# A change to a kernel

A Trainium2 kernel in Tile. Each change is traced through the code before it is run; then its result is given, and at the end why.

## The reference

~~~python
import numpy as np
def setup_inputs():
    batch, seq_len, vocab = 8, 1024, 8192
    logits = np.random.randn(batch, seq_len, vocab).astype(np.float32)
    labels = np.random.randint(0, vocab, (batch, seq_len)).astype(np.int32)
    return {
        "logits": logits,
        "labels": labels,
    }
def reference(logits: np.ndarray, labels: np.ndarray) -> np.ndarray:
    logits_max = np.max(logits, axis=-1, keepdims=True)
    exp_logits = np.exp(logits - logits_max)
    softmax = exp_logits / np.sum(exp_logits, axis=-1, keepdims=True)
    batch, seq_len, vocab = logits.shape
    one_hot = np.zeros_like(logits)
    batch_idx = np.arange(batch)[:, None]
    seq_idx = np.arange(seq_len)[None, :]
    one_hot[batch_idx, seq_idx, labels] = 1.0
    return (softmax - one_hot).astype(np.float32)
import numpy as _np_drawn
_drawn = setup_inputs
def setup_inputs():
    _np_drawn.random.seed(115843249)
    return _drawn()
~~~

## The kernel

This version passes the check below.

~~~python
from contextlib import ExitStack
import concourse.bass as bass
import concourse.tile as tile
from concourse import mybir
from concourse._compat import with_exitstack
P = 128
G = 2
SLOTS = 3
R = SLOTS * G
WIDE = [0 < b < SLOTS for b in range(32)]
LAST = 4
@with_exitstack
def kernel_body(
    ctx: ExitStack,
    tc: tile.TileContext,
    logits: bass.AP,
    labels: bass.AP,
    out: bass.AP,
):
    nc = tc.nc
    fp32 = mybir.dt.float32
    i32 = mybir.dt.int32
    i16 = mybir.dt.int16
    Act = mybir.ActivationFunctionType
    Alu = mybir.AluOpType
    x_nv = logits.flatten_outer_dims()
    o_nv = out.flatten_outer_dims()
    N, V = x_nv.shape
    T = N // P
    B = T // G
    lab_bp = labels.rearrange("a b -> (a b)").rearrange("(b q) -> b q", q=G * P)
    x_b = x_nv.rearrange("(b p j) v -> b p j v", p=P, j=G)
    o_b = o_nv.rearrange("(b p j) v -> b p j v", p=P, j=G)
    const = ctx.enter_context(tc.tile_pool(name="const", bufs=1))
    psum = ctx.enter_context(tc.tile_pool(name="psum", bufs=1, space=bass.MemoryType.PSUM))
    X = const.tile([P, SLOTS, G, V], fp32)
    lab_raw = const.tile([B, G * P], labels.dtype)
    lab_f = const.tile([B, G, P], fp32)
    ident = const.tile([B, B], fp32)
    lab = const.tile([P, G, B], fp32)
    m, s, r = (const.tile([P, T], fp32, name=n) for n in ("m", "s", "r"))
    iota = psum.tile([P, V], i16)
    lab_ps = iota[:].bitcast(fp32)[:, :T].rearrange("p (j b) -> p j b", j=G)
    with tc.tile_critical():
        sem = tc.alloc_semaphore
        got = [[sem(f"got{i}{q}") for q in range(2)] for i in range(SLOTS)]
        put = [[sem(f"put{i}{q}") for q in range(2)] for i in range(SLOTS)]
        lab_got, dve, pe, pool = (sem(n) for n in ("lab_got", "dve", "pe", "pool"))
        count = {}
        def run(engine, waits, counter, method, **operands):
            for w in waits[:-1]:
                engine.wait_ge(*w)
            instruction = getattr(engine, method)(**operands)
            for w in waits[-1:]:
                instruction._wait_ge(*w)
            step = 16 if method == "dma_start" else 1
            instruction.then_inc(counter, step)
            count[counter.name] = count.get(counter.name, 0) + step
            return counter, count[counter.name]
        w_raw = run(nc.scalar, [], lab_got, "dma_start", out=lab_raw[:], in_=lab_bp)
        w = run(nc.gpsimd, [], pool, "memset", ap=ident[:], constant=0.0)
        w_ident = run(
            nc.gpsimd, [w], pool, "affine_select",
            out=ident[:], in_=ident[:], compare_op=Alu.not_equal, fill=1.0,
            base=0, pattern=[[-1, B]], channel_multiplier=1,
        )
        made = X[:, SLOTS - 1, G - 1, :].bitcast(i16)[:, :V]
        w_made = run(
            nc.gpsimd, [], pool, "iota", out=made, pattern=[[1, V]], base=0, channel_multiplier=0
        )
        step = mybir.dt.size(labels.dtype) // 4
        lab32 = lab_raw[:].bitcast(i32).rearrange("b (p j s) -> b j p s", j=G, s=step)
        w_lab = run(nc.vector, [w_raw], dve, "tensor_copy", out=lab_f[:], in_=lab32[:, :, :, 0])
        for j in range(G):
            w = run(
                nc.tensor, [w_ident, w_lab], pe, "transpose",
                out=lab_ps[:, j, :], in_=lab_f[:, j, :], identity=ident[:],
            )
        w_turned = run(nc.vector, [w], dve, "tensor_copy", out=lab[:], in_=lab_ps)
        w_iota = run(
            nc.vector, [w_turned, w_made], dve, "tensor_scalar",
            out=iota[:].bitcast(i32), in0=made.bitcast(i32), scalar1=0, scalar2=None, op0=Alu.bitwise_or,
        )
        def per_parity(name):
            return [sem(f"{name}{j}") for j in range(G)]
        max_of, exp_of, inv_of, scl_of, sub_of = map(per_parity, ("max", "exp", "inv", "scl", "sub"))
        def slot(k):
            return X[:, k // G, k % G, :]
        def column(a, k):
            return a[:, k : k + 1]
        def load(t):
            b, j = divmod(t, G)
            k = t % R
            after = [(put[k // G][q], t // R * 16) for q in range(G)] if t >= R else []
            if WIDE[b] and j == 0:
                after = after or [w_iota] * (b == SLOTS - 1)
                run(nc.sync, after, got[k // G][0], "dma_start", out=X[:, k // G], in_=x_b[b])
                nc.sync.sem_inc(got[k // G][1], 16)
            elif not WIDE[b]:
                run(
                    nc.sync, after[j : j + 1], got[k // G][j], "dma_start",
                    out=slot(k), in_=x_b[b, :, j, :],
                )
        def row_max(k, n):
            run(
                nc.vector, [(got[k // G][k % G], n)], max_of[k % G], "tensor_reduce",
                out=column(m, k), in_=slot(k), axis=mybir.AxisListType.X, op=Alu.max, negate=True,
            )
        def row_exp(k, n):
            run(
                nc.scalar, [(max_of[k % G], n)], exp_of[k % G], "activation", out=slot(k),
                in_=slot(k), func=Act.Exp, bias=column(m, k), scale=1.0, accum_out=column(s, k),
            )
        def invert(k, n):
            run(
                nc.vector, [(exp_of[k % G], n)], inv_of[k % G], "reciprocal",
                out=column(r, k), in_=column(s, k),
            )
        def row_scale(k, n, c=slice(0, V)):
            run(
                nc.scalar, [(inv_of[k % G], n)], scl_of[k % G], "activation", out=slot(k)[:, c],
                in_=slot(k)[:, c], func=Act.Copy, bias=0.0, scale=column(r, k),
            )
        def subtract(k, n, label, c=slice(0, V)):
            run(
                nc.vector, [(scl_of[k % G], n)], sub_of[k % G], "scalar_tensor_tensor",
                out=slot(k)[:, c], in0=iota[:, c], scalar=label, in1=slot(k)[:, c],
                op0=Alu.is_equal, op1=Alu.subtract, reverse1=True,
            )
        def store(k, n, target, c=slice(0, V)):
            run(
                nc.scalar, [(sub_of[k % G], n)], put[k // G][k % G], "dma_start",
                out=target[:, c], in_=slot(k)[:, c],
            )
        def counter(engine, first):
            reg = engine.alloc_register(f"from{first}")
            engine.reg_mov(reg, first)
            return reg
        ROUNDS = T // R
        for t in range(T):
            load(t)
        row_max(0, 16)
        row_exp(0, 1)
        done = [counter(nc.vector, q + 1) for q in range(SLOTS)]
        landed = counter(nc.vector, 16)
        with nc.vector.Fori(0, ROUNDS * SLOTS, SLOTS) as b:
            for k in range(R):
                invert(k, done[k // G])
                if k == R - 1:
                    nc.vector.reg_add(landed, landed, 16)
                row_max((k + 1) % R, landed)
                subtract(k, done[k // G], lab[:, k % G, bass.ds(b + k // G, 1)])
            for reg in done:
                nc.vector.reg_add(reg, reg, SLOTS)
        done = [counter(nc.scalar, q + 1) for q in range(SLOTS)]
        with nc.scalar.Fori(0, ROUNDS * SLOTS, SLOTS) as b:
            for k in range(R):
                row_scale(k, done[k // G])
                if k == R - 1:
                    for reg in done[: SLOTS - 1]:
                        nc.scalar.reg_add(reg, reg, SLOTS)
                row_exp((k + 1) % R, done[(k + 1) % R // G])
                target = o_b[bass.ds(b + k // G, 1), :, k % G, :]
                store(k, done[k // G], target.rearrange("o p v -> (o p) v"))
            nc.scalar.reg_add(done[-1], done[-1], SLOTS)
        for t in range(ROUNDS * R, T - 1):
            k, n = t % R, t // G + 1
            invert(k, n)
            row_max(k + 1, 16 * (ROUNDS + 1))
            row_scale(k, n)
            row_exp(k + 1, n + k % G)
            subtract(k, n, lab[:, t % G, t // G : t // G + 1])
            if t == T - 3:
                run(
                    nc.scalar, [(sub_of[1], n)], put[k // G][1], "dma_start",
                    out=o_b[t // G], in_=X[:, k // G],
                )
            elif t == T - 2:
                store(k, n, o_b[t // G, :, t % G, :])
        k, n = (T - 1) % R, B
        invert(k, n)
        for q in range(4):
            c = slice(q * V // 4, (q + 1) * V // 4)
            row_scale(k, n, c)
            subtract(k, n + q, lab[:, G - 1, B - 1 : B], c)
        half = V // 2
        store(k, n + 1, o_b[B - 1, :, G - 1, :], slice(0, half))
        store(k, n + 3, o_b[B - 1, :, G - 1, :], slice(half, V))
        stored = {}
        for t in range(T):
            stored[t % R] = stored.get(t % R, 0) + 16
        stored[k] += 16
        stored[k - G - 1] -= 16
        for q in sorted(range(R), key=lambda q: (q - k - 1) % R):
            nc.scalar.wait_ge(put[q // G][q % G], stored[q])
_INS = ['logits', 'labels']
_OUTS = [((8, 1024, 8192), 'float32')]
def kernel(**inputs):
    import numpy as _np
    import concourse.bacc as _bacc
    import concourse.tile as _tile
    from concourse import mybir as _mybir
    from concourse.bass_utils import run_bass_kernel_spmd as _run
    nc = _bacc.Bacc("TRN2", target_bir_lowering=False, num_devices=1)
    arrays, args = {}, []
    for name in _INS:
        a = _np.ascontiguousarray(inputs[name])
        if a.dtype.kind in "iu":
            a = a.astype(_np.int64)
        arrays[f"in_{name}_dram"] = a
        args.append(nc.dram_tensor(f"in_{name}_dram", a.shape, _mybir.dt.from_np(a.dtype), kind="ExternalInput").ap())
    for i, (shape, dtype) in enumerate(_OUTS):
        dt = _mybir.dt.from_np(_np.dtype(dtype))
        args.append(nc.dram_tensor(f"out_{i}_dram", shape, dt, kind="ExternalOutput").ap())
    with _tile.TileContext(nc) as tc:
        kernel_body(tc, *args)
    r = _run(nc, [arrays], core_ids=[0])
    got = tuple(r.results[0][f"out_{i}_dram"] for i in range(len(_OUTS)))
    return got[0]
~~~

## The check

Each version is built for the chip and then run in the instruction-level simulator with its race detector on. The run must end, and the outputs must be finite and agree with the reference within bounds. A version can fail by a data race, a semaphore race, a deadlock, NaN or inf, wrong values, a read of memory that it has not written, or a refusal by the build. The simulator fills memory that was never written with NaN and refuses most reads of bytes that still belong to an earlier tile. Tile gives a tile its slot at its first write; tiles of one tag take their slots in the order in which the code first writes them, while other ready work may be reordered; a deadlock over slots is found when the kernel is built.

## Change 1, to the kernel above

~~~diff
--- before.py
+++ after.py
@@ -7,7 +7,7 @@
 G = 2
 SLOTS = 3
 R = SLOTS * G
-WIDE = [0 < b < SLOTS for b in range(32)]
+WIDE = [False for b in range(32)]
 LAST = 4
 @with_exitstack
 def kernel_body(
@@ -170,13 +170,7 @@
             row_scale(k, n)
             row_exp(k + 1, n + k % G)
             subtract(k, n, lab[:, t % G, t // G : t // G + 1])
-            if t == T - 3:
-                run(
-                    nc.scalar, [(sub_of[1], n)], put[k // G][1], "dma_start",
-                    out=o_b[t // G], in_=X[:, k // G],
-                )
-            elif t == T - 2:
-                store(k, n, o_b[t // G, :, t % G, :])
+            store(k, n, o_b[t // G, :, t % G, :])
         k, n = (T - 1) % R, B
         invert(k, n)
         for q in range(4):
@@ -190,7 +184,6 @@
         for t in range(T):
             stored[t % R] = stored.get(t % R, 0) + 16
         stored[k] += 16
-        stored[k - G - 1] -= 16
         for q in sorted(range(R), key=lambda q: (q - k - 1) % R):
             nc.scalar.wait_ge(put[q // G][q % G], stored[q])
 _INS = ['logits', 'labels']
~~~

### Trace

1. The hunks, in order.
   - `WIDE` becomes all False. This touches `load`: its branch, its `after` waits, the `got` semaphores and the six row buffers of `X`.
   - The tail loop now calls `store` for every t. This touches `sub_of`, `put`, `o_b` and `X`.
   - `stored[k - G - 1] -= 16` goes. This touches only the final waits on `put`.

2. Sizes: N = 8192, V = 8192, T = 64, B = 32, R = 6, ROUNDS = 10. No tile changes, so space is unchanged. `slot(k)` is 32768 bytes per partition, and `X` holds six of them.

3. `load`, first trips, before the change. For b = 0, t = 0 and 1 take the narrow branch with no waits. For b = 1 one DMA covers slots 2 and 3, and `nc.sync.sem_inc(got[k // G][1], 16)` supplies the second count. For b = 2, `after = after or [w_iota] * (b == SLOTS - 1)` gives `[w_iota]`, so the DMA over slots 4 and 5 waits on `dve`.

4. `load`, first trips, after the change. For t = 2 to 5, `WIDE[b]` is False, so `elif not WIDE[b]` runs. With t < R, `after` is `[]` and `after[j : j + 1]` is `[]`. Each DMA increments its own `got[k // G][j]` by 16. Do the consumers still find their counts? `row_max(5, ...)` waits for `got[2][1]` at 16 and `row_max(4, ...)` for `got[2][0]` at 16; one DMA supplies each. The counts are sound.

5. Did the lost wait guard anything? `made = X[:, SLOTS - 1, G - 1, :].bitcast(i16)[:, :V]` is the first 16384 bytes of slot 5. GpSimd writes it through `"iota", out=made`, and VectorE reads it in `w_iota` with `in0=made.bitcast(i32)`. The load at t = 5 is `out=slot(k)` with k = 5, which writes all 32768 bytes of that slot, `made` included.

6. Could another wait order them? Sync's queue before t = 5 holds five DMA starts, t = 0 to 4, none with a wait. Queue position says nothing about GpSimd or VectorE. The GpSimd iota itself has waits `[]`, and `w_iota` waits only for `w_turned` and `w_made`. Neither depends on a load of `X`, and no load before t = 6 depends on them. The code is inside `tc.tile_critical()` with its own semaphores, and the explicit w_iota wait was the only link from the loads before t = 6 to those accesses. So DMA write against GpSimd write, and DMA write against VectorE read, both stand unordered on the same bytes. The Trainium skill's architecture page calls the engines independent processors that meet only through semaphores, and names unsynchronised access to the same memory as a hazard.

7. Do later loads have the same gap? At t = 6, `after` is `[(put[0][0], 16), (put[0][1], 16)]` and `after[0:1]` keeps the first, the store of slot 0. At t = 11, `after[1:2]` is `(put[2][1], 16)`, the store of t = 5. At t = 63, k = 3, it is `(put[1][1], 160)`, the ten stores of t = 3 to 57. Each reuse is ordered.

8. Tail stores. The loop covers t = 60, 61, 62. At t = 60, k = 0, n = 31: `store(0, 31, o_b[30, :, 0, :])` waits for `sub_of[0]` at 31, which is the subtract of t = 60, since b = 0 to 30 makes 31 of them. At t = 61, `store(1, 31, ...)` waits for `sub_of[1]` at 31. At t = 62, k = 2, n = 32 waits for `sub_of[0]` at 32. Each target is [P, V], matching the slot. Does issuing the t = 60 store before later ScalarE work block a producer? ScalarE has already issued `row_exp(1, 31)`, while VectorE issues invert and row_max before its subtract; no cycle appears.

9. Final waits. Slot 0 has t = 0, 6, ..., 60: 11 stores, 176. Previously t = 60 was folded into the pair's DMA on `put[0][1]`, hence the removed minus 16 at index 3 - 2 - 1 = 0. Now 176 is both expected and reached. Slot 3 has 10 earlier stores plus two halves: 192, matching `stored[k] += 16`. These close.

10. Weighing: the tail and counts agree. The unordered pair of step 6 is there on every schedule. The iota may well finish before the sixth load's data lands, leaving good values, but the race detector looks at ordering, not luck. The forecast is a data race on the first half of slot 5, between the load of t = 5 and the iota staging accesses.

Verdict before the run: it fails with a data race (chance of passing: 4 in 100).

### Result

The version failed with a data race.

~~~text
RaceCondition: Single-core race (core 0)
WRITE(X_61) without proper synchronization with prior op WRITE(X_61) which is Pool instruction #8, but this WRITE is only synchronized with Pool instructions through #4. The current op is SDMA packets on HWDGE queue of SP (qSPDynamicHW) engines 0,1,2,3,4,5,6,7,8,9,10,11,12,13,14,15 (#5 on engine 0).
Prior Instruction I-77 :  PL Iota out=[dt.int16@X_61_set+81920:[[98304, 128], [1, 8192]]] pattern=[[1, 8192]] base=0 channel_multiplier=0  update:S[pool]++1
Current Instruction I-91 :  SP DMACopy out=[dt.float32@X_61_set+40960:[[49152, 128], [1, 8192]]] in=[dt.float32@in_logits_dram_set+4202496:[[16384, 128], [1, 8192]]] queue=qSPDynamicHW mode=Copy oob_is_err=True cce_op=AluOpType.bypass single_packet=False ant_dge_precooked=True  update:S[got21]+=16
~~~

## Trying a fix

Steps 5 and 6 found this: Pool #8, the iota at int16 offset 81920, and the `got21` load at float32 offset 40960 both start slot 5. `WIDE` all False bypassed `w_iota`; the narrow branch must supply that wait for t = 5, the only load touching `made`.

~~~diff
--- before.py
+++ after.py
@@ -99,5 +99,5 @@
             elif not WIDE[b]:
                 run(
-                    nc.sync, after[j : j + 1], got[k // G][j], "dma_start",
+                    nc.sync, after[j : j + 1] or [w_iota] * (t == R - 1), got[k // G][j], "dma_start",
                     out=slot(k), in_=x_b[b, :, j, :],
                 )
~~~

At t = 5 the slice is empty, so the DMA waits for `dve` at 3, after the VectorE read of `made`, which itself waits for the GpSimd iota. Later slices are never empty, so reuse waits stay. `w_iota` depends on no load of `X`, so no cycle arises. The remaining risk is a fault in the tail stores, hidden until now; their counts, 176 for slot 0 and 192 for slot 3, agree. Chance of passing: 95 in 100.

The patched version passed the check.

The run confirms that the wait at t = 5 cures the fault; the patched version was not run on a chip. It also covers the tail stores and the final counts. Only the t = 5 load carries the added wait, so all of the change stays. "The only load touching `made`" is false: t = 11 and later loads of slot 5 write those bytes too, each ordered by `put`. The wide branch is now dead code.

## Why change 1 failed

The rule that decides the case, from the Trainium skill's architecture page, is that engines meet only through semaphores and that unsynchronised access to the same memory is a hazard. Before the change, slots 4 and 5 were loaded by one DMA that waited for `w_iota`, which itself waits for `w_made`. A chip is exposed too: a late iota would overwrite logits, or a late `w_iota` would copy logits into `iota`; not run.

The trace in hindsight. The forecast was right, and by the reported cause; steps 5 and 6 decided it. Recounted: `after[1:2]` at t = 63 asks for 160, matching ten stores; slot 0 ends at 176 and slot 3 at 192. The result confirms the write against write pair; the DMA against the VectorE read in step 6 is not named by the message, but the same missing wait leaves it open. Step 10's remark that the iota may finish first is a guess about timing that no run shows. The patched version keeps the tail stores and final waits of steps 8 and 9 and passes, which supports their closing, and the check found no second fault in it.

To carry over. When a combined DMA is split or a branch switched off, list each wait that branch carried and check that the piece now touching the guarded bytes still has it or is ordered by another chain of waits, above all where a buffer first serves as scratch.
